# A change to a kernel

A Trainium2 kernel in raw Bass. Each change is traced through the code before it is run; then its result is given, and at the end why.

## The inputs

From the reference program:

~~~python
D_MODEL = 1024
BATCH = 1
SEQ = 1024
DEPTH = 2
N_META = 16
N_MIXERS = 2
N_ATTN_LAYERS = (DEPTH + N_MIXERS - 1) // N_MIXERS
N_REC_LAYERS = DEPTH // N_MIXERS
HEAD_DIM = 128
N_Q_HEADS = D_MODEL // HEAD_DIM
N_KV_HEADS = 2
GROUP = N_Q_HEADS // N_KV_HEADS
ATTN_IN = (N_Q_HEADS + 2 * N_KV_HEADS) * HEAD_DIM
WINDOW = 128
ATTN_BLOCK = 128
ROPE_THETA = 10000.0
REC_HEAD_DIM = 128
N_REC_HEADS = D_MODEL // REC_HEAD_DIM
REC_IN = 5 * D_MODEL
REC_CHUNK = 64
D_FF = 4 * D_MODEL
EPS = 1e-6
kernel_name = "hybrid_swa_hgrn2_meta_encoder"
_drawn_inputs = setup_inputs
def setup_inputs(seed: int = 0) -> dict:
    key = jax.random.key(seed)
    ks = jax.random.split(key, 16)
    nrm = lambda k, shape, scale: jax.random.normal(k, shape, jnp.float32) * scale
    return {
        "x": nrm(ks[0], (BATCH, SEQ, D_MODEL), 1.0),
        "meta_tokens": nrm(ks[1], (N_META, D_MODEL), 1.0),
        "mix_norm_w": 1.0 + nrm(ks[2], (DEPTH, D_MODEL), 0.02),
        "mlp_norm_w": 1.0 + nrm(ks[3], (DEPTH, D_MODEL), 0.02),
        "attn_w_in": nrm(ks[4], (N_ATTN_LAYERS, D_MODEL, ATTN_IN), D_MODEL ** -0.5),
        "attn_w_out": nrm(ks[5], (N_ATTN_LAYERS, N_Q_HEADS * HEAD_DIM, D_MODEL), (N_Q_HEADS * HEAD_DIM) ** -0.5),
        "attn_q_norm_w": 1.0 + nrm(ks[6], (N_ATTN_LAYERS, HEAD_DIM), 0.02),
        "attn_k_norm_w": 1.0 + nrm(ks[7], (N_ATTN_LAYERS, HEAD_DIM), 0.02),
        "attn_sink": nrm(ks[8], (N_ATTN_LAYERS, N_Q_HEADS), 0.5),
        "rec_w_in": nrm(ks[9], (N_REC_LAYERS, D_MODEL, REC_IN), D_MODEL ** -0.5),
        "rec_w_out": nrm(ks[10], (N_REC_LAYERS, D_MODEL, D_MODEL), D_MODEL ** -0.5),
        "rec_lb_fwd": nrm(ks[11], (DEPTH, D_MODEL), 0.5),
        "rec_lb_bwd": nrm(ks[12], (DEPTH, D_MODEL), 0.5),
        "rec_out_norm_w": 1.0 + nrm(ks[13], (N_REC_LAYERS, REC_HEAD_DIM), 0.02),
        "mlp_w_up": nrm(ks[14], (DEPTH, D_MODEL, D_FF), D_MODEL ** -0.5),
        "mlp_w_down": nrm(ks[15], (DEPTH, D_FF, D_MODEL), D_FF ** -0.5),
    }
def setup_inputs(seed=0):
    import zlib
    import numpy as np
    out = dict(_drawn_inputs(seed))
    spreads = {}
    factors = {'mix_norm_w': 4.807,
     'attn_q_norm_w': 8.0,
     'attn_k_norm_w': 8.0,
     'attn_sink': 8.0,
     'rec_lb_fwd': 5.987,
     'rec_lb_bwd': 5.963,
     'rec_out_norm_w': 20.901,
     'mlp_norm_w': 7.107}
    for name, (base, spread) in spreads.items():
        noise = np.random.default_rng([zlib.crc32(name.encode()), seed]).standard_normal(out[name].shape)
        drawn = base * np.exp(spread * noise) if base else spread * noise
        out[name] = __import__('jax').numpy.asarray(drawn.astype(out[name].dtype))
    for name, factor in factors.items():
        out[name] = (out[name] * factor).astype(out[name].dtype)
    return out
~~~

## The kernel

This version passes the check below. Parts that the changes do not touch are left out, as marked.

~~~python
from contextlib import ExitStack
import numpy as np
import concourse.bass as bass
from concourse import mybir
F32 = mybir.dt.float32
F32R = mybir.dt.float32r
U8 = mybir.dt.uint8
ALU = mybir.AluOpType
ACT = mybir.ActivationFunctionType
AX = mybir.AxisListType
P = 128
D = 1024
SEQ = 1024
META = 16
L = SEQ + META
KT = D // P
HEADS = 8
KV = 2
GROUP = HEADS // KV
FF = 4 * D
FF_GROUPS = FF // D
BLOCKS = SEQ // P
EPS = 1e-6
MASKED = -1e30
# ... lines 25 to 31 stand in the diff
OUT_TILES = KT
T_QKV = 0
T_ATT_OUT = T_QKV + QKV_TILES
T_MLP0 = T_ATT_OUT + OUT_TILES
MLP_TILES = FF_GROUPS * 2 * KT
T_REC = T_MLP0 + MLP_TILES
REC_TILES = HEADS * 5
T_REC_OUT = T_REC + REC_TILES
T_MLP1 = T_REC_OUT + OUT_TILES
T_END = T_MLP1 + MLP_TILES
C_QKV = 0
C_ATT_OUT = C_QKV + 3 * QKV_TILES
C_MLP0 = C_ATT_OUT + 3 * OUT_TILES
C_REC = C_MLP0 + 3 * MLP_TILES
HEAD_CHUNKS = 12
C_REC_OUT = C_REC + HEADS * HEAD_CHUNKS
C_MLP1 = C_REC_OUT + 2 * OUT_TILES
REC_V, REC_Q, REC_G, REC_FF, REC_FB = range(5)
REC_PARTS = [(1, ALL_CHUNKS), (0, REAL_CHUNKS), (4, REAL_CHUNKS), (2, ALL_CHUNKS), (3, REAL_CHUNKS)]
# ... lines 51 to 71 left out
def build_trunk(nc, x, meta_tokens, mix_norm_w, mlp_norm_w, attn_w_in, attn_w_out, attn_q_norm_w,
# ... lines 73 to 75 left out
    with ctx:
# ... lines 77 to 94 left out
        ones = at("ones", [P, P], F32, region(P * W4))
# ... lines 96 to 105 left out
        sink = small("sink", [P, HEADS])
        neg_sink = small("neg_sink", [P, HEADS])
        eps = small("eps", [P, 1])
        q_inv = small("q_inv", [P, BLOCKS + 1, HEADS])
        out_gain = small("out_gain", [P, 1])
        lb_tab = small("lb_tab", [P, 2, 2, HEADS])
        lb_max = small("lb_max", [P, 2, HEADS])
        lb = small("lb", [P, 2, HEADS])
        lb_rest = small("lb_rest", [P, 2, HEADS])
# ... lines 115 to 126 left out
        qT = at("qT", [P, HEADS, L], F32, reg_b)
# ... lines 128 to 146 left out
        o_rec = at("o_rec", [P, HEADS, SEQ], F32, reg_a)
        rec_space = {"a": [reg_a + HEADS * SEQ * W4, reg_a + 16 * ROW], "c": [reg_c + ROW, reg_c + 4 * ROW]}
# ... lines 149 to 157 left out
        queries = rec("a", "queries", [P, 2, SEQ])
        r_v = rec("a", "r_v", [P, L])
        r_q = rec("a", "r_q", [P, SEQ])
        r_vtok = rec("a", "r_vtok", [P, BLOCKS, P])
        k_tok = rec("a", "k_tok", [P, BLOCKS, P])
        meta_key = rec("a", "meta_key", [P, META])
        meta_gate = rec("a", "meta_gate", [P, META])
        gates = rec("c", "gates", [P, L + SEQ])
# ... lines 166 to 168 left out
        states = at("states", [P, 2, BLOCKS, P], F32, reg_a + HEADS * SEQ * W4)
        o_square = k_tok
        sig = at("sig", [P, 512], F32, scratch_at)
        out_tm = at("out_tm", [P, 2, BLOCKS, P], F32, reg_a)
        acc = ctx.enter_context(nc.psum_tensor("acc", [P, 2, 512], F32))
        work = ctx.enter_context(nc.psum_tensor("work", [P, 6, 512], F32))
        def sem(name):
            return ctx.enter_context(nc.semaphore(name))
# ... lines 177 to 210 left out
        masked = sem("masked")
        max_ready = sem("max_ready")
        exp_done = sem("exp_done")
        p_turned = sem("p_turned")
        p_copied = sem("p_copied")
        pv_done = sem("pv_done")
        o_scaled = sem("o_scaled")
        o_turned = sem("o_turned")
        o_hi_ready = sem("o_hi_ready")
        o_ready = sem("o_ready")
        hid_sq = sem("hid_sq")
        hid_hi_ready = sem("hid_hi_ready")
        hid_lo_ready = sem("hid_lo_ready")
        lb_ready = sem("lb_ready")
        lb_exp = sem("lb_exp")
        rec_raw = sem("rec_raw")
        rec_sig = sem("rec_sig")
        rec_part = sem("rec_part")
# ... lines 229 to 234 stand in the diff
        out_stored = [sem("out_stored0"), sem("out_stored1")]
        dve_step = sem("dve_step")
        act_step = sem("act_step")
        def hold(eng, s, value):
            if isinstance(value, int) and value <= 0:
                return
            eng.wait_ge(s, value)
            if not isinstance(value, int):
                eng.sem_inc(held, 1)
        class Steps:
            def __init__(self, eng, s):
                self.eng, self.s, self.n, self.used = eng, s, 0, 0
            def __call__(self, ins):
                ins.then_inc(self.s, 1)
                self.n = self.n + 1
                self.used += 1
                hold(self.eng, self.s, self.n)
            def loop(self, i, per):
# ... lines 253 to 258 left out
        def w_tile(w, row0, col):
            return w[row0:row0 + D, :][:, bass.ds(col, P)].rearrange("(k p) n -> p k n", p=P) \
                if isinstance(row0, int) else w[bass.ds(row0, D), :][:, bass.ds(col, P)].rearrange("(k p) n -> p k n", p=P)
        def tile_bank(e, j):
            return (e + j) % 2 if isinstance(e, int) else j % 2
        class QueryBlock:
            def __init__(self, unit, tiles_before, index, queries, col, key_col, keys, v_block, tiles, mask_col):
                self.unit = unit
                self.tiles_before = tiles_before
                self.index, self.queries, self.col = index, queries, col
# ... lines 269 to 278 left out
        def attention_steps(eng, do, step=None, per=0):
            def two(before, b, following):
                do((before, 1) if before else None, (b, 0), (b, 1), (following, 0) if following else None)
                do((b, 0), (b, 1), (following, 0) if following else None, (following, 1) if following else None)
            do(None, None, (META_QUERIES, 0), (META_QUERIES, 1))
            two(None, META_QUERIES, FIRST_BLOCK)
            two(META_QUERIES, FIRST_BLOCK, inner_block(1))
            with eng.Fori(1, BLOCKS - 2) as n:
                if step:
                    step.loop(n - 1, per)
                two(inner_block(n - 1), inner_block(n), inner_block(n + 1))
            if step:
                step.end(BLOCKS - 3, per)
            two(inner_block(BLOCKS - 3), inner_block(BLOCKS - 2), LAST_BLOCK)
            two(inner_block(BLOCKS - 2), LAST_BLOCK, None)
            do((LAST_BLOCK, 1), None, None, None)
        V_TURNED, DIAG_DONE, PAIR_DONE = 0, 1, 2
        KF_TURNED, SF_DONE, KB_TURNED, SB_DONE, OUT_DONE, SQ_SUMMED = 9, 10, 11, 12, 13, 14
        PE_EVENTS = 15
# ... lines 298 to 304 stand in the diff
        gate_f, gate_b = gates[:, META:META + SEQ], gates[:, L:L + SEQ]
        def on_pe(eng, head, event):
            hold(eng, r_pe, head * PE_EVENTS + event + 1)
        def on_act(eng, head, event):
            hold(eng, r_act, head * ACT_EVENTS + event + 1)
        def on_dve(eng, head, event):
            hold(eng, r_dve, head * DVE_EVENTS + event + 1)
# ... lines 312 to 334 stand in the diff
                        m = tr(blocks_of(0, b), r_v[:, META + b * P:META + (b + 1) * P], ident[:])
# ... lines 336 to 341 stand in the diff
                        mm(blocks_of(4, b), keys[:, 0, b * P:(b + 1) * P], qs, start=True, stop=False)
                        m = mm(blocks_of(4, b), keys[:, 1, b * P:(b + 1) * P], qs, start=False, stop=True)
                    m.then_inc(r_pe, 1)
                if 1 <= k <= LEVELS:
                    lv = k - 1
                    if lv > 0:
                        on_dve(pe, head, WIDENED + lv - 1)
                    if lv == 1:
                        on_act(pe, head, META_STATE)
                    for side, key_row in ((0, 1), (1, 0)):
                        for b in range(BLOCKS):
                            m = mm(work[:, 2 * (lv % 2) + side, b * (P // 2):(b + 1) * (P // 2)],
                                   keys[:, key_row, b * P:(b + 1) * P],
                                   half(queries[:, side], side, 1 << lv)[:, b], start=True, stop=True)
                    m.then_inc(r_pe, 1)
                if k == 8:
                    on_dve(pe, head, WIDENED + LEVELS - 1)
                    for b in range(BLOCKS - 1):
                        m = tr(blocks_of(2, b), keys[:, 0, b * P:(b + 1) * P], ident[:])
                    m.then_inc(r_pe, 1)
                if k == 9:
                    on_act(pe, head, KF_COPIED)
                    for b in range(BLOCKS - 1):
                        m = mm(blocks_of(4, b), k_tok[:, b], r_vtok[:, b], start=True, stop=True)
                    m.then_inc(r_pe, 1)
                    on_dve(pe, head, LEVELS_DONE)
                    for b in range(1, BLOCKS):
                        m = tr(blocks_of(0, b), keys[:, 1, b * P:(b + 1) * P], ident[:])
                    m.then_inc(r_pe, 1)
                if k == 10:
                    on_act(pe, head, KB_COPIED)
                    for b in range(1, BLOCKS):
                        m = mm(blocks_of(2, b), k_tok[:, b], r_vtok[:, b], start=True, stop=True)
                    m.then_inc(r_pe, 1)
                if k == 11:
                    on_dve(pe, head, SB_SCANNED)
                    for b in range(BLOCKS):
                        mm(blocks_of(4, b), r_vtok[:, b], pair_w[:, b], start=True, stop=False)
                        m = mm(blocks_of(4, b), states[:, 0, b], queries[:, 1, b * P:(b + 1) * P], start=False,
                               stop=b == BLOCKS - 1)
                        if b < BLOCKS - 1:
# ... lines 383 to 404 stand in the diff
            def widen(g_f, g_b, k_f, k_b, q_f, q_b, m, event):
                def sides(v):
                    return v.rearrange("p (n two m) -> p n two m", two=2, m=m)
                n = g_f.shape[1] // (2 * m)
                wide = [P, n, m]
                gf, gb = sides(g_f), sides(g_b)
                for v, side, g in ((k_f, 0, gf), (k_b, 1, gb), (q_f, 1, gf), (q_b, 0, gb)):
                    if v is not None:
                        s = sides(v)[:, :, side, :]
                        ins = tt(s, s, g[:, :, 1 - side, 0:1].to_broadcast(wide), ALU.mult)
                if event:
                    ins.then_inc(r_dve, 1)
                    on_dve(dve, *event)
                else:
                    step(ins)
                if k_b is not None:
                    tt(gb[:, :, 0, 0:1], gb[:, :, 0, 0:1], gb[:, :, 1, 0:1], ALU.mult)
                step(tt(gf[:, :, 0, 0:1], gf[:, :, 0, 0:1], gf[:, :, 1, 0:1], ALU.mult))
            def ops(head, k):
                if k == 0:
# ... lines 425 to 435 stand in the diff
                    on_pe(dve, head, DIAG_DONE)
                    on_act(dve, head, META_STATE)
                    nc.vector.tensor_copy(pair_w[:, 0:4].rearrange("p b t -> p (b t)"), work[:, 4])
                    step(nc.vector.tensor_copy(pair_w[:, 4:8].rearrange("p b t -> p (b t)"), work[:, 5]))
                    dve.sem_inc(r_dve, 1)
                if 1 <= k <= LEVELS:
                    lv = k - 1
                    on_pe(dve, head, PAIR_DONE + lv)
                    widen(gate_f, gate_b, keys[:, 0], keys[:, 1], queries[:, 1], queries[:, 0], 1 << lv,
                          (head, WIDENED + lv))
                    mw = 1 << lv
                    nodes = P // (2 * mw)
                    for side in range(2):
                        ins = nc.vector.copy_predicated(
                            half(pair_w[:].rearrange("p b t -> p (b t)"), side, mw),
                            level_mask[:, lv, side].rearrange("p (n m) -> p n m", m=mw).unsqueeze(1)
                            .to_broadcast([P, BLOCKS, nodes, mw]),
                            work[:, 2 * (lv % 2) + side].rearrange("p (b n m) -> p b n m", n=nodes, m=mw))
                    step(ins)
                if k == LEVELS:
                    nc.vector.tensor_copy(block_decay[:, 0], gate_f.rearrange("p (b t) -> p b t", t=P)[:, :, 0])
                    step(nc.vector.tensor_copy(block_decay[:, 1], gate_b.rearrange("p (b t) -> p b t", t=P)[:, :, 0]))
                    dve.sem_inc(r_dve, 1)
                if k == 9:
                    on_pe(dve, head, SF_DONE)
                    step(nc.vector.tensor_copy(states[:, 0, 0], meta_state[:]))
                    for b in range(BLOCKS - 1):
                        step(stt(states[:, 0, b + 1], states[:, 0, b], block_decay[:, 0, b:b + 1],
                                 work[:, 4 + b // 4, b % 4 * P:(b % 4 + 1) * P], ALU.mult, ALU.add))
                    dve.sem_inc(r_dve, 1)
                if k == 10:
                    on_pe(dve, head, SB_DONE)
                    step(nc.vector.tensor_copy(states[:, 1, BLOCKS - 2], work[:, 3, 3 * P:4 * P]))
                    for b in range(BLOCKS - 2, 0, -1):
# ... lines 470 to 483 stand in the diff
                z, scale = acc[:, k % 2, 0:wd], inv_rms[:, off:off + wd]
                o_view = o_rec[:, bass.ds(head, 1)].rearrange("p a t -> p (a t)")
                dst = {REC_V: r_v[:, off:off + wd], REC_Q: r_q[:, off - META:off - META + wd],
                       REC_G: o_view[:, off - META:off - META + wd] if part == REC_G else None,
                       REC_FF: gates[:, off:off + wd], REC_FB: gates[:, L - META + off:L - META + off + wd]}[part]
                tt(dst, z, scale, ALU.mult).then_inc(acc_free, 1)
                if part == REC_V:
                    return
                hold(dve, rec_sig, head * 9 + k - 2)
                if part in (REC_Q, REC_G):
                    step(tt(dst, dst, sig[:, 0:wd], ALU.mult))
# ... lines 495 to 509 stand in the diff
                tt(b_lo[:, n, META:], o_rec[:, n], b_hi[:, n, META:].bitcast(F32), ALU.subtract).then_inc(o_split, 1)
            step(tt(lb_max[:], lb_tab[:, :, 0], lb_tab[:, :, 1], ALU.max))
            for row in range(2):
                step(tt(lb_tab[:, :, row], lb_tab[:, :, row], lb_max[:], ALU.subtract))
            dve.sem_inc(lb_ready, 1)
            dve.wait_ge(lb_exp, 1)
            step(tt(lb_max[:], lb_tab[:, :, 0], lb_tab[:, :, 1], ALU.add))
            step(nc.vector.reciprocal(lb_max[:], lb_max[:]))
            step(tt(lb[:], lb_tab[:, :, 1], lb_max[:], ALU.mult))
            step(ts(lb_rest[:], lb[:], -1.0, 1.0, ALU.mult, ALU.add))
            head_loop(dve, slots, step, REC_STEPS)
        def act_recurrence(act):
            fn = nc.scalar.activation
            def ops(head, k):
                if k == 0:
                    on_pe(act, head, V_TURNED)
                    fn(meta_tok[0:META, 0:2].rearrange("p b t -> p (b t)"), work[0:META, 2, 0:2 * P], ACT.Copy)
                    fn(r_vtok[:].rearrange("p b t -> p (b t)"), work[:, 0:2].rearrange("p b t -> p (b t)"),
                       ACT.Copy).then_inc(r_act, 1)
                if k == 1:
                    on_pe(act, head, DIAG_DONE)
                    fn(meta_state[:], work[:, 3, 0:P], ACT.Copy).then_inc(r_act, 1)
                if k == 8:
                    on_pe(act, head, KF_TURNED)
                    fn(k_tok[:, 0:4].rearrange("p b t -> p (b t)"), work[:, 2], ACT.Copy)
                    fn(k_tok[:, 4:7].rearrange("p b t -> p (b t)"), work[:, 3, 0:3 * P], ACT.Copy).then_inc(r_act, 1)
                if k == 9:
                    on_pe(act, head, KB_TURNED)
                    fn(k_tok[:, 1:4].rearrange("p b t -> p (b t)"), work[:, 0, P:], ACT.Copy)
                    fn(k_tok[:, 4:8].rearrange("p b t -> p (b t)"), work[:, 1], ACT.Copy).then_inc(r_act, 1)
                if k == 11:
# ... lines 541 to 550 stand in the diff
                    return
                hold(act, acc_free, C_REC + head * HEAD_CHUNKS + k + 3)
                if part in (REC_Q, REC_G):
                    src = r_q[:, off - META:off - META + wd] if part == REC_Q else \
                        o_rec[:, bass.ds(head, 1), off - META:off - META + wd].rearrange("p a t -> p (a t)")
                    fn(sig[:, 0:wd], src, ACT.Sigmoid).then_inc(rec_sig, 1)
                else:
                    at0 = off if part == REC_FF else L - META + off
                    g = gates[:, at0:at0 + wd]
# ... lines 560 to 577 stand in the diff
               ACT.Exp).then_inc(lb_exp, 1)
            head_loop(act, slots)
        @block.sync
        def _(sp):
            for k in range(KT):
                sp.dma_start(x_tm[:, :, k * P:(k + 1) * P],
                             x[0, :, k * P:(k + 1) * P].rearrange("(b p) f -> p b f", p=P)).then_inc(x_loaded[k], 16)
            def load(t, slot, src):
                hold(sp, w_lo_ready, t + 1)
                sp.dma_start(w_raw[:, slot], src).then_inc(raw_loaded[slot], 16)
            def load_pairs(t0, w, row0, tiles):
                with sp.Fori(0, tiles // 2) as i:
                    for j in range(2):
                        load(t0 + i * 2 + j, j, w_tile(w, row0, i * (2 * P) + j * P))
            def load_mlp(t0, layer):
                with sp.Fori(0, FF_GROUPS) as g:
                    with sp.Fori(0, KT // 2) as i:
                        for j in range(2):
# ... lines 596 to 604 left out
            if LAYERS > 1:
                with sp.Fori(0, HEADS // 2) as i:
# ... lines 607 to 620 left out
        def _(pool):
            nc.gpsimd.memset(ones[:], 1.0).then_inc(ones_ready, 1)
            nc.gpsimd.memset(eps[:], EPS).then_inc(ones_ready, 1)
            pool.sem_inc(w_lo_ready, 2)
# ... lines 625 to 634 left out
        def _(pe):
            mm, tr = nc.tensor.matmul, nc.tensor.transpose
            def weights(t):
                hold(pe, w_lo_ready, t + 3)
            def product(c, bank, slot, hi, lo, off, n):
                hold(pe, acc_free, c + 1)
                for k in range(KT):
                    for w, a in ((w_hi, hi), (w_hi, lo), (w_lo, hi)):
                        m = mm(acc[:, bank, 0:n], w[:, slot, k], a[:, k, off:off + n],
                               start=(k == 0 and w is w_hi and a is hi), stop=(k == KT - 1 and w is w_lo))
# ... lines 645 to 653 left out
            def rms_sum(n, chunks):
                pe.wait_ge(x_ready, 1 + KT * (n + 1))
                for j, (off, width) in enumerate(chunks):
                    mm(work[:, j, 0:width], ones[:], sum_sq[:, off:off + width], start=True,
# ... lines 658 to 686 left out
            def q_squares(n):
                hold(pe, q_sq_ready, n + 1)
                hold(pe, q_sq_taken, n)
                for b in range(BLOCKS):
                    mm(work[:, 3, b:b + 1], square[:, META + b * P:META + (b + 1) * P], ones[:, 0:1],
                       start=True, stop=True)
                mm(work[0:META, 3, BLOCKS:BLOCKS + 1], square[:, 0:META], ones[:, 0:1],
                   start=True, stop=True).then_inc(q_sq_summed, 1)
            def k_squares(n):
                pe.wait_ge(q_sq_ready, n + 1)
                pe.wait_ge(q_sq_taken, n)
                for j, (off, width) in enumerate(ALL_CHUNKS):
                    m = mm(work[:, j, 0:width], ones[:], square[:, off:off + width], start=True, stop=True)
# ... lines 700 to 703 left out
            with pe.Fori(1, HEADS // 2) as i:
# ... lines 705 to 725 left out
            def scores(b, g):
                nq = b.queries
                hold(pe, q_staged, b.unit + g + 1)
                hold(pe, masked, b.unit + g)
                for hd in range(GROUP):
                    lhs = q_block[:, hd, 0:nq]
                    mm(work[0:nq, hd, 0:META], lhs, kT[:, g, 0:META], start=True, stop=True)
                    m = mm(work[0:nq, hd, META:b.width], lhs, kT[:, g, bass.ds(b.key_col, b.keys)],
                           start=True, stop=True)
                m.then_inc(scores_done, 1)
            def turn_output(b, g):
                nq = b.queries
# ... lines 738 to 742 left out
            def outputs(b, g):
                probs, nq = (probs0, probs1)[g], b.queries
# ... lines 745 to 756 left out
                for hd in range(GROUP):
                    for j in range(b.tiles):
                        n = META if j == 0 else P
                        v = v_meta[:, g * P:(g + 1) * P] if j == 0 else \
                            v_tok[:, bass.ds(b.v_block + (j - 1), 1), g * P:(g + 1) * P].rearrange("p b d -> p (b d)")
                        m = mm(acc[0:nq, 0, hd * P:(hd + 1) * P], p_keys[0:n, j, hd, 0:nq], v,
# ... lines 763 to 771 left out
            pe.sem_inc(p_copied, 2)
# ... lines 773 to 795 left out
        def _(dve):
            step = Steps(dve, dve_step)
            tt, ts, stt = nc.vector.tensor_tensor, nc.vector.tensor_scalar, nc.vector.scalar_tensor_tensor
            dve.sem_inc(acc_free, 2)
            dve.sem_inc(w_used, 2)
            def product_done(c, last):
                hold(dve, acc_done, c + 1)
                if last:
                    dve.sem_inc(w_used, 1)
            dve.sem_inc(x_ready, 1)
            def split_input(n, w, which, lo, hi, off, width):
                hold(dve, x_hi_ready, n + 1)
                stt(lo[:, bass.ds(which, 1), off:off + width], h[:, bass.ds(which, 1), off:off + width],
                    norm_w[:, w, bass.ds(which, 1)], hi[:, bass.ds(which, 1), off:off + width].bitcast(F32),
                    ALU.mult, ALU.subtract)
                hold(dve, square_ready, n + 1)
                tt(sum_sq[:, off:off + width], sum_sq[:, off:off + width], square[:, off:off + width],
                   ALU.add).then_inc(x_ready, 1)
                hold(dve, x_ready, n + 2)
            def rms_inverse(n, chunks):
                for j, (off, width) in enumerate(chunks):
                    dve.wait_ge(rms_root, n + j + 1)
                    step(nc.vector.reciprocal(inv_rms[:, off:off + width], inv_rms[:, off:off + width]))
            def add_to_h(which, c, bank, off, width, last):
                product_done(c, last)
                hs = h[:, bass.ds(which, 1), off:off + width].rearrange("p a n -> p (a n)")
                tt(hs, hs, acc[:, bank, 0:width], ALU.add).then_inc(acc_free, 1)
            def project_out(c0, n0, w, lo, hi, chunks, split):
# ... lines 824 to 827 left out
                with dve.Fori(0, KT // 2) as i:
                    for j in range(2):
# ... lines 830 to 832 left out
                        if split is not None:
                            dve.sem_inc(h_ready, 1)
                        if split:
                            split_input(n0 + i * 2 + j, w, i * 2 + j, lo, hi, off, width)
            def mlp(c0, n0, w, z_hi, z_lo, x_lo, x_hi, chunks, split):
# ... lines 838 to 840 left out
                def group(g):
                    with dve.Fori(0, KT // 2) as i:
                        for j in range(2):
                            for q, (off, wd) in enumerate(chunks):
# ... lines 845 to 847 left out
                                stt(hidden[:, s, 0:wd], acc[:, s, 0:wd], 0.0, inv_rms[:, off:off + wd], ALU.max,
                                    ALU.mult).then_inc(acc_free, 1)
                                hold(dve, hid_hi_ready, done + g * (KT * m) + n + 1)
                                zs = bass.ds(i * 2 + j, 1)
                                tt(z_lo[:, zs, off:off + wd].rearrange("p a n -> p (a n)"), hidden[:, s, 0:wd],
# ... lines 853 to 865 left out
            def head_out(c, s):
                for q, (off, wd) in enumerate(ALL_CHUNKS):
                    product_done(c + q, q == 2)
                    tt(raw[:, s, off:off + wd], acc[:, (s * 3 + q) % 2, 0:wd], inv_rms[:, off:off + wd],
                       ALU.mult).then_inc(acc_free, 1)
                hold(dve, acc_free, c + 5)
                dve.sem_inc(raw_ready, 1)
            def rotate(n, s, dst, which):
                hold(dve, swap_done, n * 32 + 32)
                step(stt(swapped[:, s], swapped[:, s], qk_gain[:, which, 1:2], sin, ALU.mult, ALU.mult))
                step(stt(dst, raw[:, s], qk_gain[:, which, 0:1], cos, ALU.mult, ALU.mult))
                step(tt(dst, dst, swapped[:, s], ALU.add))
                dve.sem_inc(rope_done, 1)
            def take_q_sum(n):
                hold(dve, q_sq_summed, n + 1)
                nc.vector.tensor_copy(q_inv[:, 0:BLOCKS, bass.ds(n, 1)],
                                      work[:, 3, 0:BLOCKS].rearrange("p (b a) -> p b a", a=1))
                step(nc.vector.tensor_copy(q_inv[0:META, BLOCKS, bass.ds(n, 1)], work[0:META, 3, BLOCKS:BLOCKS + 1]))
                dve.sem_inc(q_sq_taken, 1)
            def norm_k(n):
                dve.wait_ge(k_root, n - 7)
                step(nc.vector.reciprocal(square[:], square[:]))
                step(tt(kT[:, n - 8], kT[:, n - 8], square[:], ALU.mult))
                dve.sem_inc(q_sq_taken, 1)
            step(nc.vector.memset(q_inv[:], 1.0))
            dve.wait_ge(rope_loaded, 16)
            qh = lambda n: qT[:, bass.ds(n, 1)].rearrange("p a n -> p (a n)")
# ... lines 893 to 897 left out
            with dve.Fori(1, HEADS // 2) as i:
# ... lines 899 to 903 left out
            step.end(HEADS // 2 - 1, 8)
# ... lines 905 to 910 left out
            for g in range(KV):
                for q, (off, wd) in enumerate(ALL_CHUNKS):
                    product_done(30 + 3 * g + q, q == 2)
                    tt(vT[:, g, off:off + wd], acc[:, (3 * g + q) % 2, 0:wd], inv_rms[:, off:off + wd],
                       ALU.mult).then_inc(acc_free, 1)
                if g == 0:
                    norm_k(9)
            dve.sem_inc(q_inv_ready, 1)
            dve.wait_ge(q_inv_ready, 2)
            step(nc.vector.reciprocal(q_inv[:], q_inv[:]))
            step(ts(q_inv[:], q_inv[:], float(P) ** -0.5, None, ALU.mult))
            dve.sem_inc(q_inv_ready, 1)
            dve.wait_ge(band_loaded, 16)
            def soft_max(b, g):
                probs, nq, w = (probs0, probs1)[g], b.queries, b.width
                hold(dve, scores_done, b.unit + g + 1)
                hold(dve, pv_done, b.unit + (g - 1))
                for hd in range(GROUP):
                    ins = nc.vector.tensor_tensor_reduce(
                        probs[0:nq, hd, 0:w], work[0:nq, hd, 0:w], band_mask[0:nq, b.mask_col:b.mask_col + w],
                        1.0, LOWEST, ALU.add, ALU.max, row_max[0:nq, hd:hd + 1])
                step(ins)
                dve.sem_inc(masked, 1)
                qi = q_inv[0:nq, bass.ds(b.index, 1), g * GROUP:(g + 1) * GROUP].rearrange("p a h -> p (a h)")
                heads = slice(g * GROUP, (g + 1) * GROUP)
                step(stt(row_max[0:nq], row_max[0:nq], -1.0, qi, ALU.mult, ALU.mult))
                step(tt(neg_max[0:nq, g], row_max[0:nq], neg_sink[0:nq, heads], ALU.min))
                step(tt(sink_exp[0:nq, g], neg_max[0:nq, g], sink[0:nq, heads], ALU.add))
                dve.sem_inc(max_ready, 1)
            def split_output(b, g):
                nq = b.queries
                hold(dve, o_hi_ready, b.unit + g + 1)
                cols = bass.ds(b.col, nq)
                step(tt(a_lo[:, g * GROUP:(g + 1) * GROUP, cols],
                        acc[:, 1, :].rearrange("p (h d) -> p h d", h=GROUP)[:, :, 0:nq],
                        a_hi[:, g * GROUP:(g + 1) * GROUP, cols].bitcast(F32), ALU.subtract))
                dve.sem_inc(o_ready, 1)
            def scale_output(b, g):
                nq = b.queries
                hold(dve, exp_done, b.unit + g + 1)
                step(tt(den[0:nq, g], den[0:nq, g], sink_exp[0:nq, g], ALU.add))
                step(nc.vector.reciprocal(rden[0:nq], den[0:nq, g]))
                hold(dve, pv_done, b.unit + g + 1)
                hold(dve, o_turned, b.unit + g)
                step(tt(o_tok[0:nq], acc[0:nq, 0, :].rearrange("p (h d) -> p h d", h=GROUP),
                        rden[0:nq].unsqueeze(2).to_broadcast([nq, GROUP, P]), ALU.mult))
                dve.sem_inc(o_scaled, 1)
# ... lines 958 to 964 left out
            step(ts(neg_sink[:], sink[:], -1.0, None, ALU.mult))
# ... lines 966 to 982 left out
        def _(act):
            fn = nc.scalar.activation
# ... lines 985 to 995 left out
            act.dma_start(out_gain[:], col(rec_out_norm_w[0])).then_inc(small_loaded, 16)
# ... lines 997 to 1000 left out
            def split_input(n, w, which, hi, off, width):
                ds = bass.ds(which, 1)
                fn(hi[:, ds, off:off + width], h[:, ds, off:off + width], ACT.Identity,
                   scale=norm_w[:, w, ds]).then_inc(x_hi_ready, 1)
                hold(act, x_ready, n + 1)
                fn(square[:, off:off + width].rearrange("p (a n) -> p a n", a=1), h[:, ds, off:off + width],
                   ACT.Square).then_inc(square_ready, 1)
            def rms_roots(n, chunks):
                for j, (off, width) in enumerate(chunks):
                    act.wait_ge(rms_summed, n + j + 1)
                    fn(inv_rms[:, off:off + width], work[:, j, 0:width], ACT.Sqrt, bias=eps[:],
                       scale=1.0 / D).then_inc(rms_root, 1)
# ... lines 1013 to 1017 left out
            def mlp(c0, z_hi, chunks):
# ... lines 1019 to 1021 left out
                with act.Fori(0, FF_GROUPS) as g:
                    with act.Fori(0, KT // 2) as i:
                        for j in range(2):
                            for q, (off, wd) in enumerate(chunks):
# ... lines 1026 to 1028 left out
                                fn(hidden[:, s, 0:wd], hidden[:, s, 0:wd], ACT.Square).then_inc(hid_sq, 1)
                                hold(act, hid_sq, n + 1)
                                fn(z_hi[:, bass.ds(i * 2 + j, 1), off:off + wd].rearrange("p a n -> p (a n)"),
# ... lines 1032 to 1034 left out
            for k in range(KT):
                act.wait_ge(turned, k + 1)
                b0 = 3 * (k % 2)
                fn(h[:, k, 0:META], work[:, b0 + 2, 0:META], ACT.Copy)
                fn(h[:, k, META:META + 512], work[:, b0, :], ACT.Copy)
                fn(h[:, k, META + 512:], work[:, b0 + 1, :], ACT.Copy).then_inc(h_ready, 1)
# ... lines 1041 to 1045 left out
            def head(n, s):
# ... lines 1047 to 1050 left out
                fn(square[:], raw[:, s], ACT.Square).then_inc(q_sq_ready, 1)
            def k_norm_root(n):
                act.wait_ge(q_sq_summed, n + 1)
                for j, (off, wd) in enumerate(ALL_CHUNKS):
                    r = fn(square[:, off:off + wd], work[:, j, 0:wd], ACT.Sqrt, bias=eps[:], scale=1.0 / P)
# ... lines 1056 to 1058 left out
            with act.Fori(1, HEADS // 2) as i:
# ... lines 1060 to 1067 left out
            fn(square[:], raw[:, 1], ACT.Square).then_inc(q_sq_ready, 1)
            k_norm_root(9)
            act.wait_ge(q_inv_ready, 1)
            fn(q_inv[:], q_inv[:], ACT.Sqrt, bias=eps[:], scale=1.0 / P).then_inc(q_inv_ready, 1)
# ... lines 1072 to 1075 left out
            for g in range(KV):
                for b in range(0, BLOCKS, 4):
                    fn(v_tok[:, b:b + 4, g * P:(g + 1) * P],
                       work[:, 2 * g + b // 4, :].rearrange("p (b d) -> p b d", b=4), ACT.Copy).then_inc(v_copied, 1)
            fn(v_meta[:], work[0:META, 4, 0:KV * P], ACT.Copy).then_inc(v_copied, 1)
            act.wait_ge(q_inv_ready, 3)
            def stage_q(b, g):
                hold(act, scores_done, b.unit + g)
                fn(q_block[:, :, 0:b.queries], qT[:, g * GROUP:(g + 1) * GROUP, bass.ds(b.col, b.queries)],
                   ACT.Copy).then_inc(q_staged, 1)
            def exps(b, g):
                probs, nq, w = (probs0, probs1)[g], b.queries, b.width
                hold(act, max_ready, b.unit + g + 1)
                for hd in range(GROUP):
                    head = g * GROUP + hd
                    fn(probs[0:nq, hd, 0:w], probs[0:nq, hd, 0:w], ACT.Exp, bias=neg_max[0:nq, g, hd:hd + 1],
                       scale=q_inv[0:nq, bass.ds(b.index, 1), head:head + 1].rearrange("p a h -> p (a h)"),
                       accum_out=den[0:nq, g, hd:hd + 1])
                fn(sink_exp[0:nq, g], sink_exp[0:nq, g], ACT.Exp).then_inc(exp_done, 1)
            def copy_p(b, g):
                e, nq = b.tiles_before + g * b.tiles, b.queries
                for j in range(b.tiles):
                    hold(act, p_turned, e + (j - 1))
                    n = META if j == 0 else P
                    fn(p_keys[0:n, j, :, 0:nq],
                       work[0:n, 4 + tile_bank(e, j), :].rearrange("p (h q) -> p h q", h=GROUP)[:, :, 0:nq],
                       ACT.Copy).then_inc(p_copied, 1)
            def split_o(b, g):
                hold(act, o_turned, b.unit + g + 1)
                fn(a_hi[:, g * GROUP:(g + 1) * GROUP, bass.ds(b.col, b.queries)],
                   acc[:, 1, :].rearrange("p (h d) -> p h d", h=GROUP)[:, :, 0:b.queries],
# ... lines 1107 to 1128 left out
            for n in range(KT):
# ... lines 1130 to 1132 left out
                fn(out_tm[:, n % 2, 4:8].rearrange("p b f -> p (b f)"), work[:, 2 * (n % 2) + 1],
# ... lines 1134 to 1150 left out
~~~

## The check

Each version is built for the chip and then run in the instruction-level simulator with its race detector on. The run must end, and the outputs must be finite and agree with the reference within bounds. A version can fail by a data race, a semaphore race, a deadlock, NaN or inf, wrong values, a read of memory that it has not written, or a refusal by the build. The simulator fills memory that was never written with NaN and refuses most reads of bytes that still belong to an earlier tile.

## Change 1, to the kernel above

~~~diff
--- before.py
+++ after.py
@@ -25,7 +25,7 @@
 LOWEST = -3e38
 LEVELS = 7
 LAYERS = 2
-REC_STEPS = 2 * 52
+REC_STEPS = 2 * 59
 ALL_CHUNKS = [(0, 352), (352, 344), (696, 344)]
 REAL_CHUNKS = [(META, 512), (META + 512, 512)]
 QKV_TILES = HEADS + 2 * KV
@@ -229,6 +229,7 @@
         r_pe = sem("r_pe")
         r_act = sem("r_act")
         r_dve = sem("r_dve")
+        head_done = sem("head_done")
         o_hi_split = sem("o_hi_split")
         o_split = sem("o_split")
         out_copied = [sem("out_copied_dve"), sem("out_copied_act")]
@@ -298,7 +299,7 @@
         V_COPIED, META_STATE, KF_COPIED, KB_COPIED, OUT_SQUARED, OUT_ROOT = range(6)
         ACT_EVENTS = 6
         STARTED, DIAG_COPIED, WIDENED = 0, 1, 2
-        LEVELS_DONE, SF_SCANNED, SB_SCANNED, HEAD_DONE = 9, 10, 11, 12
+        LEVELS_DONE, SF_SCANNED, SB_SCANNED, GATED = 9, 10, 11, 12
         DVE_EVENTS = 13
         PART_CHUNKS = [(part, q, off, wd, q == len(chunks) - 1)
                        for part, (_, chunks) in enumerate(REC_PARTS) for q, (off, wd) in enumerate(chunks)]
@@ -312,23 +313,22 @@
         def half(row, side, m):
             return row.rearrange("p (b n two m) -> p b n two m", two=2, m=m, n=P // (2 * m))[:, :, :, side, :]
         def head_loop(eng, slots, step=None, per=0):
-            slots(None, 0, 0)
+            slots(None, None, 0, 0)
+            slots(None, 0, 1, 1)
             with eng.Fori(0, HEADS // 2 - 1) as i:
                 if step:
                     step.loop(i, per)
                 for j in range(2):
-                    slots(i * 2 + j, i * 2 + (j + 1), (j + 1) % 2)
+                    slots(i * 2 + j, i * 2 + (j + 1), i * 2 + (j + 2), j)
             if step:
                 step.end(HEADS // 2 - 1, per)
-            slots(HEADS - 2, HEADS - 1, 1)
-            slots(HEADS - 1, None, 0)
+            slots(HEADS - 2, HEADS - 1, None, 0)
         def pe_recurrence(pe, product, weights):
             mm, tr = nc.tensor.matmul, nc.tensor.transpose
             def blocks_of(bank, b, width=P):
                 return work[:, bank + b // 4, b % 4 * P:b % 4 * P + width]
             def piece(head, k):
                 if k == 0:
-                    on_dve(pe, head, STARTED)
                     tr(work[0:META, 2, 0:P], meta_key[:], ident[:])
                     tr(work[0:META, 2, P:2 * P], r_v[:, 0:META], ident[:])
                     for b in range(BLOCKS):
@@ -336,6 +336,7 @@
                     m.then_inc(r_pe, 1)
                 if k == 1:
                     on_act(pe, head, V_COPIED)
+                    on_dve(pe, head, STARTED)
                     mm(work[:, 3, 0:P], meta_tok[0:META, 0], meta_tok[0:META, 1], start=True, stop=True)
                     for b in range(BLOCKS):
                         qs = r_q[:, b * P:(b + 1) * P]
@@ -383,22 +384,27 @@
                             m = mm(blocks_of(4, b), states[:, 1, b], queries[:, 0, b * P:(b + 1) * P], start=False,
                                    stop=True)
                     m.then_inc(r_pe, 1)
-                if k == 12:
-                    on_act(pe, head, OUT_SQUARED)
-                    for j in range(2):
-                        m = mm(work[:, j], ones[:], o_square[:, 4 * j:4 * j + 4].rearrange("p b t -> p (b t)"),
-                               start=True, stop=True)
-                    m.then_inc(r_pe, 1)
-            def slots(head, proj, parity):
-                for k in range(13):
-                    if head is not None:
-                        piece(head, k)
-                    if proj is not None and k < HEAD_CHUNKS:
+            def sum_squares(head):
+                on_act(pe, head, OUT_SQUARED)
+                on_dve(pe, head, GATED)
+                for j in range(2):
+                    m = mm(work[:, 4 + j], ones[:], o_square[:, 4 * j:4 * j + 4].rearrange("p b t -> p (b t)"),
+                           start=True, stop=True)
+                m.then_inc(r_pe, 1)
+            def slots(finished, head, proj, parity):
+                for k in range(HEAD_CHUNKS):
+                    if proj is not None:
                         part, q, off, wd, last = PART_CHUNKS[k]
                         slot = (5 * parity + part) % 2
                         if q == 0:
                             weights(T_REC + proj * 5 + part)
                         product(C_REC + proj * HEAD_CHUNKS + k, k % 2, slot, b_hi, b_lo, off, wd)
+                    if k == 0 and finished is not None:
+                        sum_squares(finished)
+                    if head is not None:
+                        piece(head, k)
+                if proj is None:
+                    sum_squares(head)
             head_loop(pe, slots)
         def dve_recurrence(dve, step, product_done):
             tt, ts, stt = nc.vector.tensor_tensor, nc.vector.tensor_scalar, nc.vector.scalar_tensor_tensor
@@ -425,11 +431,7 @@
                     ts(keys[:, 0], gate_f, -1.0, 1.0, ALU.mult, ALU.add)
                     ts(keys[:, 1], gate_b, -1.0, 1.0, ALU.mult, ALU.add)
                     tt(queries[:, 1], r_q[:], gate_f, ALU.mult)
-                    tt(queries[:, 0], r_q[:], gate_b, ALU.mult)
-                    ts(meta_key[:], gates[:, 0:META], -1.0, 1.0, ALU.mult, ALU.add)
-                    step(nc.vector.tensor_copy(meta_gate[:], gates[:, 0:META]))
-                    for lv in range(4):
-                        widen(meta_gate[:], meta_gate[:], meta_key[:], None, None, None, 1 << lv, None)
+                    step(tt(queries[:, 0], r_q[:], gate_b, ALU.mult))
                     dve.sem_inc(r_dve, 1)
                     on_pe(dve, head, V_TURNED)
                 if k == 1:
@@ -470,14 +472,25 @@
                         step(stt(states[:, 1, b - 1], states[:, 1, b], block_decay[:, 1, b:b + 1],
                                  work[:, 2 + b // 4, b % 4 * P:(b % 4 + 1) * P], ALU.mult, ALU.add))
                     dve.sem_inc(r_dve, 1)
-                if k == 12:
-                    on_act(dve, head, OUT_ROOT)
-                    inv = k_tok[:].rearrange("p b t -> p (b t)")
-                    step(nc.vector.reciprocal(inv, inv))
-                    step(tt(inv, inv, work[:, 4:6].rearrange("p b t -> p (b t)"), ALU.mult))
+                if k == HEAD_CHUNKS - 1:
+                    on_act(dve, head, OUT_SQUARED)
                     gated = o_rec[:, bass.ds(head, 1)].rearrange("p a t -> p (a t)")
-                    step(stt(gated, inv, out_gain[:], gated, ALU.mult, ALU.mult))
+                    step(stt(gated, work[:, 4:6].rearrange("p b t -> p (b t)"), out_gain[:], gated, ALU.mult, ALU.mult))
                     dve.sem_inc(r_dve, 1)
+            def normalize(head, quarter):
+                on_act(dve, head, OUT_ROOT)
+                cols = slice(quarter * 256, (quarter + 1) * 256)
+                inv = k_tok[:].rearrange("p b t -> p (b t)")[:, cols]
+                step(nc.vector.reciprocal(inv, inv))
+                gated = o_rec[:, bass.ds(head, 1), cols].rearrange("p a t -> p (a t)")
+                step(tt(gated, gated, inv, ALU.mult))
+                if quarter == 3:
+                    dve.sem_inc(head_done, 1)
+            def meta_keys():
+                ts(meta_key[:], gates[:, 0:META], -1.0, 1.0, ALU.mult, ALU.add)
+                step(nc.vector.tensor_copy(meta_gate[:], gates[:, 0:META]))
+                for lv in range(4):
+                    widen(meta_gate[:], meta_gate[:], meta_key[:], None, None, None, 1 << lv, None)
             def leave(head, k):
                 part, q, off, wd, last = PART_CHUNKS[k]
                 product_done(C_REC + head * HEAD_CHUNKS + k, last)
@@ -495,15 +508,23 @@
                 else:
                     i = part - REC_FF
                     step(ts(dst, dst, lb_rest[:, i, bass.ds(head, 1)], lb[:, i, bass.ds(head, 1)], ALU.mult, ALU.add))
-            def slots(head, proj, parity):
-                for k in range(13):
+            def slots(finished, head, proj, parity):
+                for k in range(HEAD_CHUNKS):
+                    if proj is not None and k == HEAD_CHUNKS - 1:
+                        leave(proj, k)
                     if head is not None:
                         ops(head, k)
-                    if proj is not None and k < HEAD_CHUNKS:
+                    if proj is not None and k < HEAD_CHUNKS - 1:
                         leave(proj, k)
-                    if proj is None and k < HEADS - 1:
-                        split_head(k)
+                    if proj is not None and k == 9:
+                        meta_keys()
+                    if finished is not None and k < 4:
+                        normalize(finished, k)
+                    if proj is None and 4 <= k < 4 + HEADS - 1:
+                        split_head(k - 4)
                 if proj is None:
+                    for quarter in range(4):
+                        normalize(head, quarter)
                     split_head(HEADS - 1)
             def split_head(n):
                 dve.wait_ge(o_hi_split, n + 1)
@@ -541,10 +562,10 @@
                     on_pe(act, head, OUT_DONE)
                     fn(o_square[:].rearrange("p b t -> p (b t)"), work[:, 4:6].rearrange("p b t -> p (b t)"),
                        ACT.Square).then_inc(r_act, 1)
-                if k == 12:
-                    on_pe(act, head, SQ_SUMMED)
-                    fn(o_square[:].rearrange("p b t -> p (b t)"), work[:, 0:2].rearrange("p b t -> p (b t)"),
-                       ACT.Sqrt, bias=eps[:], scale=1.0 / P).then_inc(r_act, 1)
+            def root(head):
+                on_pe(act, head, SQ_SUMMED)
+                fn(o_square[:].rearrange("p b t -> p (b t)"), work[:, 4:6].rearrange("p b t -> p (b t)"),
+                   ACT.Sqrt, bias=eps[:], scale=1.0 / P).then_inc(r_act, 1)
             def leave(head, k):
                 part, q, off, wd, last = PART_CHUNKS[k]
                 if part == REC_V:
@@ -560,18 +581,22 @@
                     fn(g, g, ACT.Sigmoid).then_inc(rec_sig, 1)
             def split_head(n):
                 act.wait_ge(acc_free, C_REC_OUT + 2)
-                if n == HEADS - 1:
-                    on_dve(act, HEADS - 1, HEAD_DONE)
+                act.wait_ge(head_done, n + 1)
                 fn(b_hi[:, n, META:], o_rec[:, n], ACT.Copy).then_inc(o_hi_split, 1)
-            def slots(head, proj, parity):
-                for k in range(13):
+            def slots(finished, head, proj, parity):
+                for k in range(HEAD_CHUNKS):
+                    if k == 0 and finished is not None:
+                        root(finished)
+                    if proj is not None and k == HEAD_CHUNKS - 1:
+                        leave(proj, k)
                     if head is not None:
                         ops(head, k)
-                    if proj is not None and k < HEAD_CHUNKS:
+                    if proj is not None and k < HEAD_CHUNKS - 1:
                         leave(proj, k)
-                    if proj is None and k < HEADS - 1:
-                        split_head(k)
+                    if proj is None and 4 <= k < 4 + HEADS - 1:
+                        split_head(k - 4)
                 if proj is None:
+                    root(head)
                     split_head(HEADS - 1)
             act.wait_ge(lb_ready, 1)
             fn(lb_tab[:].rearrange("p a b c -> p (a b c)"), lb_tab[:].rearrange("p a b c -> p (a b c)"),
~~~

### Trace

1. Hunks in order.
 - REC_STEPS goes from 104 to 118.
 - `head_done` is a new semaphore.
 - DVE event 12 is renamed GATED.
 - `head_loop` passes (finished, head, proj, parity).
 - PE piece 0 loses the STARTED wait and piece 1 gains it.
 - The sum of squares moves from work banks 0, 1 to 4, 5 and into the next head's slot 0. Projections now precede pieces.
 - On DVE, meta key work leaves ops 0 for `meta_keys()` at k=9 of the projecting slots. The gain and gate multiply moves to k=11, and `normalize` runs in quarters.
 - On ACT, `root` runs at the next slot 0, and `split_head` waits on `head_done`.

2. Do the new slot calls cover all heads? Call one projects 0, and call two has head 0 and projection 1. Fori runs i=0..2: trip 0 gives (0,1,2),(1,2,3), the middle trip (2,3,4),(3,4,5), and the last (4,5,6),(5,6,7). The closing call is (6,7,None). Parity j equals proj parity in every case. Head 7 is finished by the `if proj is None` tails on all three engines.

3. Is 59 steps per head right? Removed from ops 0: one copy step plus four `widen` calls of two steps each, 9 in all; one step on queries is added. `meta_keys` gives the 9 back. Old k=12 had 3; now k=11 has 1 and `normalize` has 4×2=8. The sum is 52 − 9 + 1 + 9 − 3 + 1 + 8 = 59. Every loop trip holds all three roles, so 118 fits. The body of `Steps.loop` is left out, but its `per` argument matches the count.

4. Do event numbers still follow issue order?
 - PE: SQ_SUMMED is number 14. `sum_squares(finished)` comes before `piece(head, 0)`, so it is the fifteenth increment of the finished head, before V_TURNED of the next.
 - ACT: `root(finished)` stands before `ops(head, 0)`, so OUT_ROOT is the sixth.
 - DVE: GATED follows SB_SCANNED as the thirteenth.
 - `normalize` increments only `head_done`, so r_dve keeps 13 per head.

5. Piece 0 no longer waits for STARTED. Who orders `tr(work[0:META, 2, 0:P], meta_key[:], ident[:])` after the DVE writes? Slot 0 first issues `product(C_REC + proj * 12, ...)`, which holds acc_free ≥ C_REC + 12·proj + 1. With two initial increments that means the previous projection's chunk 10 is freed. Chunk 10 is left at k=10, after `meta_keys()` at k=9, whose last instruction is a `step` and hence waited for. For head 0 this is projection 1 waiting on chunk 10 of projection 0. In the closing call there is no product, but `sum_squares(6)` waits GATED of head 6, issued at k=11 after `meta_keys` of head 7. The same chains cover r_v, written at k=0..2.

6. Does `meta_keys()` read finished gates? PART_CHUNKS has V at 0–2, Q at 3–4, G at 5–6, FF at 7–9 and FB at 10–11. Gates columns 0..15 lie in chunk 7, off 0 width 352, completed by a step in `leave(proj, 7)`. As for write after read, meta_key of the current head was read in piece 0, and ops 0 ends with `on_pe(dve, head, V_TURNED)`. That also protects r_v from `leave(proj, 0)`.

7. Does PE still get keys and queries after STARTED? Piece 1 now holds both V_COPIED and STARTED before its first use. DVE ops 0 overwrites queries that PE read at the previous k=11: the DVE passed OUT_SQUARED at its k=11, and ACT posts that after OUT_DONE. The new head's last gate chunk is left just before ops 11, and each `leave` ends in a step.

8. Banks 4, 5: OUT matmuls, ACT Square, DVE `stt(gated, work[:, 4:6]...)`, PE sums, ACT root, next head's diagonal.
 - Square against the DVE read: `on_act(dve, head, OUT_SQUARED)` separates them, so no two engines are in a bank together.
 - DVE read against PE sums: `on_dve(pe, head, GATED)`, posted after a waited step.
 - Root against the next diagonal, banks 4, 5 at piece 1: V_COPIED of the next head is r_act ≥ 6·head+1, which includes root's own increment. A count that must contain root cannot be met early.
 The stt has one PSUM input, which the Trainium skill's PSUM page permits.

9. Banks 0–2 in piece 0: KB turns in 0, 1 were copied before KB_COPIED, held at k=10, and SB sums in 2, 3 were scanned before SB_SCANNED, held at k=11. Head 0 inherits earlier phases; its acc_free wait comes after DVE consumed the inverse rms, hence after the ACT roots read those banks.

10. k_tok now lives longer. ACT root writes it at slot 0, DVE normalizes quarters at k=0..3, and ACT rewrites it at k=8. Could k=8 overtake? ACT holds KF_TURNED; PE piece 8 holds WIDENED+6, posted by DVE at k=7, after quarter 3 with waited steps. `normalize` itself holds OUT_ROOT. Columns 0..255 up to 768..1023 cover all 1024.

11. Can the reordering deadlock? product(proj, k) before piece(head, k) needs chunk k−2 freed, and DVE frees that after ops k−2, which needs only piece k−2, already issued. At k=11 DVE and ACT both leave chunk 11 before ops 11, and PE issues product 11 before piece 11, so DVE's OUT_SQUARED wait sits behind nothing circular. At slot 0, root waits SQ_SUMMED, which waits GATED from a finished slot. Weights: tile t needs tile t−2 released; part 4 at k=10 needs part 2, last left at k=6.

12. Closing call: ACT `split_head(k-4)` at k=4..10 handles heads 0..6 and waits head_done ≥ n+1. Head 6 is posted by quarter 3 at k=3, so the last of these needs 7 and gets it. DVE's `split_head` waits o_hi_split from ACT; ACT by then waits only on PE and head_done, both ahead. Then PE `sum_squares(7)`, ACT `root(7)`, DVE four quarters make head_done 8, ACT splits head 7, DVE follows. Only DVE increments `head_done`, after a waited step, so the old HEAD_DONE wait is replaced for every head.

13. Values: the former product inv · out · gain · gate becomes (out · gain · gate) · inv. Square reads the same raw out. The reassociation changes rounding only, and the reciprocal input is a root with eps inside, so it stays positive.

14. Weighing: no fault was found. The riskiest access is the PE read of meta_key without STARTED; `hold(pe, acc_free, c + 1)` closes it, and `on_dve(pe, head, GATED)` closes the closing call. What remains is the unseen body of `Steps` and the resource cost of one more semaphore and more register-held offsets. The forecast is a pass.

Verdict before the run: it passes the check (chance of passing: 88 in 100).

### Result

The version passed the check.

## Why change 1 passed

A near version failed with a data race:

~~~text
PsumBankConflict: PSUM bank conflict (core 0): Activation READ(work) and the earlier DVE READ(work) both use PSUM bank 6, partitions 0-31, and nothing orders them: the earlier instruction is DVE instruction #882 and engine Activation is only synchronized with DVE instructions through #880.
[cut]
~~~

From that version to this one:

~~~diff
--- before.py
+++ after.py
@@ -474,5 +474,5 @@
                     dve.sem_inc(r_dve, 1)
                 if k == HEAD_CHUNKS - 1:
-                    on_pe(dve, head, OUT_DONE)
+                    on_act(dve, head, OUT_SQUARED)
                     gated = o_rec[:, bass.ds(head, 1)].rearrange("p a t -> p (a t)")
                     step(stt(gated, work[:, 4:6].rearrange("p b t -> p (b t)"), out_gain[:], gated, ALU.mult, ALU.mult))
~~~

The change moves the gain and gate multiply to `k == HEAD_CHUNKS - 1`. There DVE reads `work[:, 4:6]`, the banks that ACT squares into `o_square` in the same slot. Both follow the PE's OUT_DONE. The version passes because DVE first executes `on_act(dve, head, OUT_SQUARED)`, whose increment sits on ACT's Square, so the two reads are in sequence.

The near version had `on_pe(dve, head, OUT_DONE)` in that place. Each engine then waited for the PE alone, and nothing ordered DVE against ACT. Its message reports Activation READ(work) and the earlier DVE READ(work) in PSUM bank 6, partitions 0-31, DVE being known to ACT only through #880 while the reader is #882. The pair is likely Square and the `stt`; the message gives no source lines. Bank 6 fits `work[:, 4]` if `acc` takes banks 0 and 1.

The rule is in the message and on the Trainium skill's PSUM page: two engines in one bank and quadrant collide, reads against reads included.

The later users are held too: the PE's sums wait for OUT_SQUARED and GATED, root waits for SQ_SUMMED, and the next diagonal waits for V_COPIED, a count that includes root's increment.

On a chip. No chip run of this version is shown, and a pass in the simulator leaves that open.

The trace in hindsight. Step 8 decided it: it names `on_act(dve, head, OUT_SQUARED)` as what separates the two reads, although step 14 ranked the `meta_key` read as riskier.

Step 7 is false in "each `leave` ends in a step": for REC_V it returns straight after the `tt` with `then_inc(acc_free, 1)`.
Step 12 is false in "waits only on PE and head_done": ACT's `split_head` also holds `act.wait_ge(acc_free, C_REC_OUT + 2)`, met once DVE has left head 7's last chunk.
Step 4 is false in "increments only `head_done`": the eight steps of `normalize` per head also increment `dve_step`.
Step 11 is false in "needs only piece k−2": DVE's ops 1 also holds `on_act(dve, head, META_STATE)`, which ACT posts after that same piece, so no deadlock follows.

The 59 steps recount correctly. Head 0's banks in step 9 and the weight slots in step 11 rest partly on left-out lines; the pass found no fault there.

To carry over. When a change lets a second engine read a PSUM bank that another engine already reads after the same producer, check for a wait between the two readers; a wait on the shared producer does not order them.
